# A change to a kernel

A Trainium2 kernel in raw Bass. Each change is traced through the code before it is run; then its result is given, and at the end why.

## The inputs

From the reference program:

~~~python
D_MODEL = 1024
BATCH = 1
SEQ = 512
DEPTH = 1
MIX_WIDTH = D_MODEL
MOBA_WIDTH = MIX_WIDTH // 2
MOBA_HEAD_DIM = 64
MOBA_HEADS = MOBA_WIDTH // MOBA_HEAD_DIM
MOBA_BLOCK = 256
MOBA_TOPK = 3
QUERY_CHUNK = 128
GDN_WIDTH = MIX_WIDTH - MOBA_WIDTH
GDN_HEAD_DIM = 128
GDN_HEADS = GDN_WIDTH // GDN_HEAD_DIM
GDN_CONV = 4
GDN_CHUNK = 64
IN_SPLITS = (MOBA_WIDTH,) * 4 + (GDN_WIDTH,) * 4 + (GDN_HEADS, GDN_HEADS)
IN_WIDTH = sum(IN_SPLITS)
RMS_EPS = 1e-6
NEG_INF = -1e30
A_HEADS = 4
A_DK = 128
A_DV = 128
A_CHUNK = 64
A_QK_W = A_HEADS * A_DK
A_V_W = A_HEADS * A_DV
B_HEADS = 8
B_KV_GROUPS = 2
B_HPG = B_HEADS // B_KV_GROUPS
B_HEAD_DIM = 64
B_Q_W = B_HEADS * B_HEAD_DIM
B_KV_W = B_KV_GROUPS * B_HEAD_DIM
CMP_LEN = 32
CMP_STRIDE = 16
CMP_HIDDEN = 256
SEL_LEN = 64
SEL_TOPK = 16
WINDOW = 512
Q_BLOCK = 128
FORCE_SCORE = 1e4
NEG = -1e30
ROPE_THETA = 500000.0
ROT_DIM = B_HEAD_DIM // 4
D_FF = 4 * D_MODEL
EPS = 1e-6
N_IN = int(sum(IN_SIZES))
def setup_inputs(seed=0):
    out = dict(first_inputs(seed))
    for name, value in second_inputs(seed + 1).items():
        if name != "x":
            out[name + "_2"] = value
    return out
def setup_inputs(seed=0):
    import zlib
    import numpy as np
    out = dict(_drawn_inputs(seed))
    spreads = {}
    factors = {'norm1_g_2': 5.4,
     'lb_param_2': 2.814,
     'hgrn_norm_g_2': 8.0,
     'cmp_pe_k_2': 8.0,
     'cmp_pe_v_2': 38.128,
     'cmp_w1_k_2': 2.87,
     'cmp_w2_k_2': 2.875,
     'norm2_g_2': 14.184,
     'final_g_2': 7.791}
    for name, (base, spread) in spreads.items():
        noise = np.random.default_rng([zlib.crc32(name.encode()), seed]).standard_normal(out[name].shape)
        drawn = base * np.exp(spread * noise) if base else spread * noise
        out[name] = __import__('jax').numpy.asarray(drawn.astype(out[name].dtype))
    for name, factor in factors.items():
        out[name] = (out[name] * factor).astype(out[name].dtype)
    return out
~~~

## The kernel

This version passes the check below. Parts that the changes do not touch are left out, as marked.

~~~python
from contextlib import ExitStack
import numpy as np
import concourse.bass as bass
from concourse import mybir
F32 = mybir.dt.float32
F32R = mybir.dt.float32r
I32 = mybir.dt.int32
ALU = mybir.AluOpType
ACT = mybir.ActivationFunctionType
AX = mybir.AxisListType.X
P = 128
T = 512
NT = T // P
D = 1024
KD = D // P
NC = 512
EPS = 1e-6
# ... lines 18 to 25 left out
UPS = 4
D1_SLABS = 3
Q1_SLABS = 4
O1_SLABS = 2
# ... lines 30 to 32 left out
BR_UNITS = 8
# ... lines 34 to 36 left out
U_DZ = U_D1 + UPS * D1_SLABS
U_Q1 = U_DZ + UPS
U_O1 = U_Q1 + UPS * Q1_SLABS
U_B2 = U_O1 + UPS * O1_SLABS
U_AI = U_B2 + UPS * B2_SLABS
U_Q2 = U_AI + UPS
U_GATE = U_Q2 + UPS * Q2_SLABS
U_BR = U_GATE + UPS * GATE_SLABS
U_O2 = U_BR + BR_UNITS
U_FF = U_O2 + UPS * O2_SLABS
SLAB_D1 = 1
SLAB_DZ = SLAB_D1 + D1_SLABS
SLAB_Q1 = SLAB_DZ + 1
SLAB_O1 = SLAB_Q1 + Q1_SLABS
SLAB_B2 = SLAB_O1 + O1_SLABS
SLAB_AI = SLAB_B2 + B2_SLABS
SLAB_Q2 = SLAB_AI + 1
SLAB_GATE = SLAB_Q2 + Q2_SLABS
# ... lines 55 to 58 left out
U_HALF = UPS * FF1_SLABS + 2 * FF2_UNITS
N_UNITS = U_FF + FF_HALVES * U_HALF
SLAB_END = SLAB_FF + FF_HALVES * SLABS_HALF
RING = 4
# ... lines 63 to 113 left out
def two_blocks(nc, units, consts, params, x, w_ba, norm_post, final_g, positions, pe_kv, w1_kv, w2_kv, out):
# ... lines 115 to 119 left out
    with ctx:
# ... lines 121 to 125 left out
        SMALL = sb("small", [P, 384], F32, 14.5)
# ... lines 127 to 129 left out
        X = sb("residual", [P, NT, D], F32, 48)
        ht_hi = sb("ht_hi", [P, KD, T], F32R, 64)
        ht_lo = sb("ht_lo", [P, KD, T], F32R, 80)
        def const(name):
            a, b = CONST_COLS[name]
            return C[:, a:b]
        def param(name, k=0, n=1):
            a = PARAM_COLS[name][0] + k
            return PAR[:, a:a + n]
        ident = const("ident")
# ... lines 140 to 142 left out
        xn = sb("normalized", [P, NT, D], F32, 160)
# ... lines 144 to 148 left out
        diag = sb("rstd_diagonal", [P, T], F32, 204)
# ... lines 150 to 163 left out
        mixed = sb("mixed", [P, NT, D], F32, 96)
        post_w = sb("norm_post_sb", [P, D], F32, 196)
        acc = [nc.alloc_psum_tensor(f"acc{b}", [P, NC], F32) for b in range(4)]
        aux = [nc.alloc_psum_tensor(f"aux{b}", [P, NC], F32) for b in range(4)]
        consts_in, ident_in, params_in = sem("consts_in"), sem("ident_in"), sem("params_in")
        diag_ready, row_summed, row_ready = sem("diag_ready"), sem("row_summed"), sem("row_ready")
# ... lines 170 to 172 left out
        raw_in = [sem(f"raw_in{j}") for j in range(RING)]
# ... lines 174 to 177 left out
        acc_out = [sem(f"acc_out{b}") for b in range(4)]
        dve = sem("dve_step")
        flipped = sem("flipped")
        flip_hi = sem("flip_hi")
        flip_lo = sem("flip_lo")
# ... lines 183 to 199 left out
        def alone(eng):
            eng.sem_inc(wait_passed, 1)
# ... lines 202 to 206 left out
        def weight_piece(pe, unit, j, b, k0, hi, lo, slab, first, last, tokens_out):
# ... lines 208 to 210 left out
            if first:
                pe.wait_ge(acc_out[b], slab)
            for kk in range(2):
                k = k0 + kk
                cols = slice(b * P, (b + 1) * P)
# ... lines 216 to 233 left out
        def slab_in_pieces(pe, unit, hi, lo, slab, tokens_out, units=UPS):
            at = [0]
            def fill(n):
                for p in range(at[0], min(at[0] + n, 4 * units)):
                    j, b = divmod(p, 4)
                    weight_piece(pe, unit + j, j, b, 2 * j, hi, lo, slab, j == 0, j == units - 1, tokens_out)
                at[0] += n
            return fill
# ... lines 242 to 246 left out
        def flip_chunk(pe, source, k, n):
            if n >= 4:
                pe.wait_ge(flip_lo, n - 3)
                pe.wait_ge(flip_hi, n - 3)
            for t in range(NT):
                done = nc.tensor.transpose(aux[k % 4][:, t * P:(t + 1) * P], source(t, k), ident)
            done.then_inc(flipped, 1)
# ... lines 254 to 256 left out
        def residual_chunk(t, k):
            return X[:, t, k * P:(k + 1) * P]
        def weight_unit(pe, unit, j, hi, lo, slab, tokens_out, count):
            pe.wait_ge(flip_lo, count + 2 * j + 2)
            for b in range(4):
                weight_piece(pe, unit + j, j, b, 2 * j, hi, lo, slab, j == 0, j == UPS - 1, tokens_out)
        def opening_slab(pe, unit, slab, tokens_out, count, chunk_ready, rows):
            for k in range(4):
                chunk_ready(k)
                flip_chunk(pe, residual_chunk, k, count + k)
            pe.wait_ge(flip_lo, count + 2)
            fill = slab_in_pieces(pe, unit, ht_hi, ht_lo, slab, tokens_out)
            for k in range(4, KD):
                fill(1)
                chunk_ready(k)
                flip_chunk(pe, residual_chunk, k, count + k)
            weight_unit(pe, unit, 1, ht_hi, ht_lo, slab, tokens_out, count)
            weight_unit(pe, unit, 2, ht_hi, ht_lo, slab, tokens_out, count)
            pe.wait_ge(flip_lo, count + KD)
            pe.wait_ge(consts_in, 16)
            pe.wait_ge(diag_ready, rows + 1)
            nc.tensor.matmul(aux[0][:], const("ones"), diag[:], start=True, stop=True).then_inc(row_summed, 1)
            weight_unit(pe, unit, 3, ht_hi, ht_lo, slab, tokens_out, count)
        def flip_hi_part(act, hi, chunks, count, weight, first=0):
            for k in range(first, chunks):
                act.wait_ge(flipped, count + k + 1)
                nc.scalar.activation(hi[:, k], aux[k % 4][:], ACT.Copy, scale=weight(k)).then_inc(flip_hi, 1)
        def flip_lo_chunk(eng, hi, lo, k, count, weight):
            eng.wait_ge(flip_hi, count + k + 1)
            nc.vector.scalar_tensor_tensor(out=lo[:, k], in0=aux[k % 4][:], scalar=weight(k),
                                           in1=hi[:, k].bitcast(F32), op0=ALU.mult,
                                           op1=ALU.subtract).then_inc(flip_lo, 1)
        def flip_lo_part(eng, hi, lo, chunks, count, weight):
            for k in range(chunks):
                flip_lo_chunk(eng, hi, lo, k, count, weight)
        FLIP1, FLIP_MIXED = 0, KD
        FLIP2 = FLIP_MIXED + KD
        FLIP_A, FLIP_B = FLIP2 + KD, FLIP2 + KD + 4
        FLIP3 = FLIP_B + 4
        def rsqrt(step, v, y, t):
            step(nc.vector.tensor_scalar(y.bitcast(I32), v.bitcast(I32), -0.5, float(0x5f3759df),
# ... lines 298 to 304 left out
        def rstd_diagonal(step):
            for t in range(NT):
                done = nc.vector.tensor_scalar(diag[:, t * P:(t + 1) * P], ident, rstd[:, t:t + 1], None, ALU.mult)
                if t < NT - 1:
                    step(done)
            done.then_inc(diag_ready, 1)
        def rstd_row(eng, rows):
            eng.wait_ge(row_summed, rows + 1)
            nc.vector.tensor_copy(R[:], aux[0][:]).then_inc(row_ready, 1)
            eng.wait_ge(row_ready, rows + 1)
        def small(a, n):
            return SMALL[:, a:a + n]
        ff_scale = small(348, 4)
        ss, rstd, tmp4 = small(0, 4), small(4, 4), small(8, 4)
# ... lines 319 to 325 stand in the diff
        scored = sem("scored")
        biased = sem("biased")
        probs = sem("probs_ready")
        probs_flipped = sem("probs_flipped")
# ... lines 330 to 339 left out
        def attention_on_tensor(pe, first, steps, B, score, values, fill):
            def scores(n):
# ... lines 342 to 349 left out
                score(n, B.scores[n % B.ring][:, :w], slice(t * P, (t + 1) * P), w).then_inc(scored, 1)
            def flip(n):
# ... lines 352 to 354 left out
                for j in range(n % NT + 1):
                    done = nc.tensor.transpose(B.flips[n % len(B.flips)][:, j * P:(j + 1) * P],
                                               B.pr[:, n % B.ring, j * P:(j + 1) * P], ident)
# ... lines 358 to 377 left out
        def attention_on_scalar(act, first, steps, B, beside):
# ... lines 379 to 383 left out
            for n in range(steps + B.lag):
                if n < steps:
# ... lines 386 to 389 left out
                    nc.scalar.activation(B.pr[:, n % B.ring, :w], B.pr[:, n % B.ring, :w], ACT.Exp,
                                         scale=-1.0, bias=nmin[:, m:m + 1],
# ... lines 392 to 395 left out
        def attention_on_vector(eng, first, steps, B, step, stage, parts, opened, bias, gate, result, beside):
# ... lines 397 to 402 left out
            def negate(n):
# ... lines 404 to 408 left out
                nc.vector.tensor_tensor_reduce(
                    out=B.pr[:, n % B.ring, :w], in0=B.scores[n % B.ring][:, :w], in1=bias(n)[:, T - w:],
                    scale=1.0, scalar=3.0e38, op0=ALU.add, op1=ALU.min,
# ... lines 412 to 442 left out
        on = {n: sem(n) for n in names}
# ... lines 444 to 460 left out
        HB = {n: sb(f"hgrn_{n}", [P, T], F32, 160 + 2 * i) for i, n in enumerate(hn)}
# ... lines 462 to 493 left out
        fin_w = sb("final_sb", [P, D], F32, 192)
        sq4 = sb("half_squares", [P, NC], F32, 196)
        last_y = [small(352 + t, 1) for t in range(NT)]
# ... lines 497 to 521 left out
        def hgrn_head_on_tensor(pe, h, fill):
            KD, KT, QL, KL = (HB[f"{n}{h % 2}"] for n in ("KD", "KT", "QL", "KL"))
# ... lines 524 to 529 left out
            for t in range(NT):
                done = nc.tensor.transpose(aux[0][:, t * P:(t + 1) * P], KL[:, t * P:(t + 1) * P], ident)
# ... lines 532 to 534 left out
            for t in range(NT):
                a, m, z = t * P, t * P + CHUNKS, (t + 1) * P
                qd = PB2[:, h]
                nc.tensor.matmul(aux[1][0:CHUNKS, a:m], KD[:, a:m], qd[:, a:m], start=True, stop=True)
                nc.tensor.matmul(aux[1][0:CHUNKS, m:z], KT[:, a:m], qd[:, m:z], start=True, stop=True)
                done = nc.tensor.matmul(aux[1][CHUNKS:P, m:z], KD[:, m:z], qd[:, m:z], start=True, stop=True)
            done.then_inc(on["h_attn"], 1)
            fill(3)
# ... lines 543 to 549 left out
            fill(3)
# ... lines 551 to 558 left out
                    done = nc.tensor.matmul(o, QL[:, t * P:(t + 1) * P], HB["SS"][:, (t - 1) * P:t * P],
                                            start=False, stop=True)
            done.then_inc(on["h_o"], 1)
            if h >= 2:
                for k in range(3):
# ... lines 564 to 571 stand in the diff
                pe.wait_ge(acc_out[b], SLAB_Q2)
            for h in range(HG):
                hgrn_head_on_tensor(pe, h, slab_in_pieces(pe, h * UPS + U_Q2, ht_hi, ht_lo, h + SLAB_Q2, h >= 2))
            fill = slab_in_pieces(pe, U_GATE, ht_hi, ht_lo, SLAB_GATE, False)
            fill(1)
            pe.wait_ge(on["rot_used"], N_ROPED)
            rotate(pe, aux[0], ROPED[-1])
            fill(10)
            for kv in range(2):
# ... lines 581 to 593 left out
                if kv == 0:
                    fill(4)
# ... lines 596 to 598 left out
                    fill(1)
                    pe.wait_ge(flip_lo, FLIP_A + 2)
            pe.wait_ge(flip_lo, FLIP_A + 4)
# ... lines 602 to 605 left out
            gates = [slab_in_pieces(pe, U_GATE + UPS * n, ht_hi, ht_lo, SLAB_GATE + n, False)
# ... lines 607 to 661 left out
            fill = slab_in_pieces(pe, U_O2 + UPS, mt_hi, mt_lo, SLAB_O2 + 1, True)
            fill(6)
            for k in range(4):
                for t in range(NT):
                    if k == 0:
                        pe.wait_ge(acc_out[t], SLAB_O2 + 1)
# ... lines 668 to 670 left out
            for k in range(4, KD):
                for t in range(NT):
                    if k == 4:
                        pe.wait_ge(acc_out[t], SLAB_O2 + 2)
# ... lines 675 to 679 left out
            for f in range(FF_HALVES):
                if f:
                    with pe.Fori(0, FF1_SLABS) as i:
                        weight_slab(pe, i * UPS + (f * U_HALF + U_FF), ht_hi, ht_lo, i + (f * SLABS_HALF + SLAB_FF), False)
                with pe.Fori(0, FF_HALVES - f) as n:
                    weight_slab(pe, n * FF2_UNITS + (f * U_HALF + U_FF + UPS * FF1_SLABS), ff_hi, ff_lo,
                                n + (f * SLABS_HALF + SLAB_FF + FF1_SLABS), True, units=FF2_UNITS,
                                operand=(on["fflo_s"], f * 16 + 1))
            slab, unit, paired = SLAB_END - 1, N_UNITS - FF2_UNITS, FF2_UNITS - 2
# ... lines 689 to 694 left out
        def hgrn_exps_on_scalar(act, h):
# ... lines 696 to 701 left out
            nc.scalar.activation(HB[f"KD{h % 2}"][:], HB["B"][:], ACT.Exp, scale=-1.0).then_inc(on["h_exps"], 1)
# ... lines 703 to 713 left out
            nc.scalar.activation(HB["SQ"][:], aux[3][:], ACT.Square).then_inc(on["h_oa"], 1)
        def act_second(act):
            act.dma_start(pos[:], positions).then_inc(pos_in, 16)
            flip_hi_part(act, ht_hi, 4, FLIP2, lambda k: param("norm1", k))
            act.wait_ge(on["post_done"], 12)
# ... lines 719 to 725 stand in the diff
                act.wait_ge(acc_out[b], SLAB_AI)
            nc.scalar.activation(PB2[:, 4:8], PB2[:, 4:8], ACT.Tanh, scale=0.5).then_inc(on["h_th"], 1)
            act.wait_ge(on["h_th"], 1)
            act.wait_ge(on["lb_done"], 1)
            for h in range(HG):
                nc.scalar.activation(LF[:, h], PB2[:, 4 + h], ACT.Ln, scale=c1[:, h:h + 1],
                                     bias=c2[:, h:h + 1]).then_inc(on["h_lf"], 1)
            hgrn_exps_on_scalar(act, 0)
            hgrn_exps_on_scalar(act, 1)
            for b in range(4):
                wait_bank(act, b, SLAB_AI, U_AI + UPS - 1)
                nc.scalar.activation(VH[:, b], acc[b][:], ACT.Copy, scale=rstd[:, b:b + 1]).then_inc(acc_out[b], 1)
# ... lines 738 to 744 left out
            for h in range(HG):
# ... lines 746 to 748 left out
                for b in range(4):
                    wait_bank(act, b, h + SLAB_Q2, h * UPS + (U_Q2 + UPS - 1))
                    if h >= 2:
                        nc.scalar.activation(PA2[:, h - 1, b], acc[b][:], ACT.Copy,
                                             scale=rstd[:, b:b + 1]).then_inc(acc_out[b], 1)
                    else:
                        nc.scalar.activation(PB2[:, h * 4 + (8 + b)], acc[b][:], ACT.Copy).then_inc(acc_out[b], 1)
# ... lines 756 to 760 left out
            for b in range(4):
                act.wait_ge(acc_out[b], SLAB_GATE)
# ... lines 763 to 801 left out
            def gates_tanh(n, gate, at):
                for b in range(4):
                    act.wait_ge(acc_out[b], SLAB_GATE + n + 1)
                nc.scalar.activation(gate[:, at:at + 4], gate[:, at:at + 4], ACT.Tanh,
                                     scale=0.5).then_inc(on["gate_tanh"], 1)
# ... lines 807 to 812 left out
            flip_hi_part(act, yb_hi, 4, FLIP_B, lambda k: 1.0)
            with act.Fori(0, 2) as s:
                for b in range(4):
                    act.wait_ge(on["m_merged"], s * 4 + (b + 1))
                    nc.scalar.activation(mt_hi[:, s * 4 + b], gate_b[:, s * 4 + b], ACT.Copy, scale=0.5)\
                        .then_inc(on["mt_hi_s"], 1)
            flip_hi_part(act, ht_hi, KD, FLIP3, lambda k: param("norm2", k))
            for t in range(NT):
                act.wait_ge(acc_out[t], SLAB_FF)
                nc.scalar.activation(xn[:, t], X[:, t], ACT.Square,
                                     accum_out=ss[:, t:t + 1]).then_inc(on["x3_squares"], 1)
            with act.Fori(0, FF_HALVES) as f:
                with act.Fori(0, FF1_SLABS) as i:
                    for b in range(4):
                        act.wait_ge(on["fflo_s"], f * 16 + i * 4 + 1)
                        wait_bank(act, b, f * SLABS_HALF + i + SLAB_FF, f * U_HALF + i * UPS + (U_FF + UPS - 1))
                        nc.scalar.activation(ff_r[:, b], acc[b][:], ACT.Relu).then_inc(acc_out[b], 1)
                    for b in range(4):
# ... lines 831 to 848 stand in the diff
            V = nc.vector
            def mean_root(squares):
                eng.wait_ge(squares, NT)
                step(V.tensor_scalar(ss, ss, 1.0 / D, EPS, ALU.mult, ALU.add))
                rsqrt(step, ss, rstd, tmp4)
            def rotary_tables():
# ... lines 855 to 857 left out
                step(V.tensor_scalar(ang, turns, const("inv_freq"), None, ALU.mult))
                for s, quarter in ((0, 0.25), (1, 0.0)):
                    red = rope[:, s]
                    step(V.tensor_scalar(turns, ang, float(1 / (2 * np.pi)), quarter, ALU.mult, ALU.add))
# ... lines 862 to 864 left out
                    for part in TWO_PI_PARTS[1:]:
                        step(V.scalar_tensor_tensor(out=red, in0=turns, scalar=-float(part), in1=red,
                                                    op0=ALU.mult, op1=ALU.add))
                    if s == 0:
                        step(V.tensor_scalar(red, red, float(np.pi / 2), None, ALU.add))
                    done = V.tensor_scalar(red, red, 3.1415925, -3.1415925, ALU.min, ALU.max)
# ... lines 871 to 882 stand in the diff
                    wait_bank(eng, b, i + SLAB_B2, i * UPS + (U_B2 + UPS - 1))
                    V.tensor_tensor(PB2[:, i * 4 + b], acc[b][:], R[:], ALU.mult).then_inc(acc_out[b], 1)
            feature_slab_out(0)
            V.tensor_tensor(c1, param("lb", 0, 4), param("lb", 4, 4), ALU.subtract).then_inc(on["lb_in"], 1)
# ... lines 887 to 893 left out
            for b in range(4):
                eng.wait_ge(acc_out[b], SLAB_AI)
# ... lines 896 to 907 left out
            def hgrn_gates_on_vector(h):
                B, E, KD, KT, QL, KL = HB["B"], HB["E"], *(HB[f"{n}{h % 2}"] for n in ("KD", "KT", "QL", "KL"))
# ... lines 910 to 940 left out
            def hgrn_head_on_vector(h):
# ... lines 942 to 962 left out
                V.tensor_reduce(heads(h_ss)[:, :, one], HB["SQ"][:].rearrange("p (t d) -> p t d", t=NT),
                                AX, ALU.add).then_inc(on["h_summed"], 1)
            hgrn_gates_on_vector(0)
            hgrn_gates_on_vector(1)
            for h in range(HG):
# ... lines 968 to 974 left out
                if h == 2:
                    for b in range(4):
                        eng.wait_ge(acc_out[b], SLAB_Q2 + 2)
# ... lines 978 to 1012 left out
            def scale_gate(n, b, gate, at):
                wait_bank(eng, b, SLAB_GATE + n, U_GATE + UPS * n + UPS - 1)
                V.tensor_tensor(gate[:, at + b], acc[b][:], R[:], ALU.mult).then_inc(acc_out[b], 1)
# ... lines 1016 to 1076 left out
            def branch_a_out(s, b):
# ... lines 1078 to 1081 left out
                V.scalar_tensor_tensor(out=chunk, in0=chunk, scalar=1.0, in1=acc[b][:], op0=ALU.add,
                                       op1=ALU.mult).then_inc(acc_out[b], 1)
# ... lines 1084 to 1109 left out
            with eng.Fori(0, 2) as s:
                for b in range(4):
                    both = gate_b[:, s * 4 + b]
                    wait_bank(eng, b, s + (SLAB_BR + 2), s * 2 + (U_BR + 5))
                    V.scalar_tensor_tensor(out=TM[:, b % 2], in0=both, scalar=1.0, in1=acc[b][:], op0=ALU.add,
                                           op1=ALU.mult).then_inc(acc_out[b], 1)
                    eng.wait_ge(acc_out[b], s + (SLAB_BR + 3))
# ... lines 1117 to 1120 left out
            def add_to_residual(slab, last_unit, n, scale=None):
                for b in range(4):
                    wait_bank(eng, b, slab, last_unit)
                    cols = X[:, b, n * NC:(n + 1) * NC] if isinstance(n, int) else X[:, b, bass.ts(n, NC)]
                    if scale is None:
                        V.tensor_tensor(cols, cols, acc[b][:], ALU.add).then_inc(acc_out[b], 1)
                    else:
                        V.scalar_tensor_tensor(out=cols, in0=acc[b][:], scalar=scale[:, b:b + 1], in1=cols,
                                               op0=ALU.mult, op1=ALU.add).then_inc(acc_out[b], 1)
            for i in range(O2_SLABS):
                add_to_residual(i + SLAB_O2, i * UPS + (U_O2 + UPS - 1), i)
                for k in range(4 * i, 4 * i + 4):
                    flip_lo_chunk(eng, ht_hi, ht_lo, k, FLIP3, lambda k: param("norm2", k))
            mean_root(on["x3_squares"])
            step(V.tensor_tensor(ff_scale, rstd, rstd, ALU.mult))
            for f in range(FF_HALVES):
                with eng.Fori(0, FF1_SLABS) as i:
                    for b in range(4):
                        eng.wait_ge(acc_out[b], f * SLABS_HALF + i + (SLAB_FF + 1))
                        V.tensor_tensor(ff_s[:, b], ff_r[:, b], ff_r[:, b], ALU.mult).then_inc(on["square_s"], 1)
                    for b in range(4):
                        eng.wait_ge(on["ffhi_s"], f * 16 + i * 4 + (b + 1))
                        V.tensor_tensor(ff_lo[:, i * 4 + b], ff_s[:, b], ff_hi[:, i * 4 + b].bitcast(F32),
                                        ALU.subtract).then_inc(on["fflo_s"], 1)
                with eng.Fori(0, FF_HALVES - f) as n:
# ... lines 1146 to 1154 stand in the diff
            new = slice(NC, D)
            def add_half(t):
# ... lines 1157 to 1182 stand in the diff
                sp.wait_ge(on["final_s"], t + 1)
                sp.wait_ge(on["final_n"], t + 1)
                sp.dma_start(rows[:, t], xn[:, t]).then_inc(stored, 16)
            sp.wait_ge(stored, 16 * NT)
        block = ctx.enter_context(nc.Block())
        @block.sync
        def _(sp):
            rows = x.rearrange("(t p) d -> p t d", p=P)
            def columns_in(q):
                cols = slice(q * 2 * P, (q + 1) * 2 * P)
                sp.dma_start(X[:, :, cols], rows[:, :, cols]).then_inc(x_in[q], 16)
            def unit_in(j):
                sp.dma_start(raw[:, j].rearrange("p k n -> p (k n)"), units[j]).then_inc(raw_in[j], 16)
# ... lines 1196 to 1201 left out
            sp.wait_ge(x_in[2], 16)
            unit_in(2)
            sp.wait_ge(x_in[3], 16)
            sp.dma_start(C[:, P:], consts[:, P:]).then_inc(consts_in, 16)
            unit_in(3)
            sp.dma_start(wba[:].rearrange("p k n -> p (k n)"), w_ba).then_inc(small_in, 16)
            keys_first = U_O1 // RING + 1
            def units_in(first, last):
                with sp.Fori(first, last) as i:
                    for j in range(RING):
                        sp.wait_ge(w_split, i * RING + (j - RING + 1))
                        sp.dma_start(raw[:, j].rearrange("p k n -> p (k n)"),
                                     units[i * RING + j]).then_inc(raw_in[j], 16)
            units_in(1, keys_first)
            for pair in range(4):
                sp.wait_ge(on["k_split_1"], pair + 1)
                turned = others_turned if pair else first_turned
                sp.dma_start(kt1[0:DH, pair].bitcast(F32), ks1[DH:P, pair].bitcast(F32)).then_inc(turned, 16)
                sp.dma_start(kt1[DH:P, pair].bitcast(F32), ks1[0:DH, pair].bitcast(F32)).then_inc(turned, 16)
            units_in(keys_first, N_UNITS // RING)
            sp_rest(sp)
        @block.gpsimd
        def _(pool):
            def split(unit, i, j, reused, pieces):
# ... lines 1226 to 1232 left out
                if pieces == 1:
                    done = nc.gpsimd.tensor_tensor(w_lo[:, slot], raw[:, j], w_hi[:, slot].bitcast(F32), ALU.subtract)
                else:
                    for kk in range(2):
                        for first in (0, NC // 2):
                            cols = slice(first, first + NC // 2)
# ... lines 1239 to 1244 stand in the diff
                    pool.wait_ge(biased, MOBA + NT * (head + 1))
                    nc.gpsimd.tensor_scalar(bias[:], bias[:], 0.25, None, ALU.mult).then_inc(alibi_scaled, 1)
                    t = head - 2
                    if t >= 0:
                        if t == 0:
                            pool.wait_ge(on["go_rs_ready"], 1)
                        nc.gpsimd.tensor_tensor(GO[:, t], GO[:, t], spread(go_rs[:, t * HG:(t + 1) * HG], DG),
                                                ALU.mult).then_inc(on["go_scaled"], 1)
                        pool.wait_ge(on["go_scaled"], t + 1)
                        nc.gpsimd.tensor_tensor(DZ[:, t], DZ[:, t], GO[:, t].rearrange("p h d -> p (h d)"),
# ... lines 1255 to 1265 stand in the diff
                for h in range(HG):
                    done = nc.tensor.matmul(bank[:, h * P:(h + 1) * P], left(h), right(h), start=start, stop=stop)
                return done
            pe.wait_ge(on["tg_ready"], n + 1)
            nc.tensor.matmul(aux[0][:], const("ones"), G["TG"][:], start=True, stop=True)
            nc.tensor.matmul(aux[1][:], const("ones"), G["IB"][:], start=True, stop=True).then_inc(on["row_sums"], 1)
            fill(1)
# ... lines 1273 to 1276 left out
            fill(5)
            pe.wait_ge(on["u0"], n + 1)
            for h in range(HG):
                done = nc.tensor.transpose(aux[0][:, h * P:(h + 1) * P], G["U"][:, h], ident)
            done.then_inc(on["t0"], 1)
            fill(1)
            pe.wait_ge(on["t0_out"], n + 1)
            for m in range(6):
# ... lines 1285 to 1289 left out
                fill(1)
# ... lines 1291 to 1298 left out
            fill(1)
# ... lines 1300 to 1315 left out
        def _(pe):
            for count in (*acc_ready, scored):
                pe.sem_inc(count, 1)
# ... lines 1319 to 1329 left out
            fill = slab_in_pieces(pe, U_DZ, ht_hi, ht_lo, SLAB_DZ, True)
# ... lines 1331 to 1347 left out
            nc.tensor.matmul(aux[2][:, 16:32], const("ones"), gcol, start=True,
                             stop=True).then_inc(on["gate_cols"], 1)
            fill(2)
            pe.wait_ge(on["gate_done"], 1)
            for by_token in (False, True):
                with pe.Fori(2 * by_token, 2 * by_token + 2) as n:
                    fill = slab_in_pieces(pe, n * UPS + U_Q1, ht_hi, ht_lo, n + SLAB_Q1, by_token)
                    delta_tile_on_tensor(pe, n, fill)
            for b in range(4):
                pe.wait_ge(acc_out[b], SLAB_O1)
# ... lines 1358 to 1374 left out
        def delta_tile_on_scalar(act, n):
# ... lines 1376 to 1385 left out
            nc.scalar.activation(G["WN"][:], aux[0][:], ACT.Copy, scale=-1.0).then_inc(on["wn_out"], 1)
# ... lines 1387 to 1389 left out
        def _(act):
            for count in (*acc_out, on["conv_silu"]):
                act.sem_inc(count, 1)
# ... lines 1393 to 1398 left out
            for t in range(NT):
                nc.scalar.activation(xn[:, t], X[:, t], ACT.Square,
                                     accum_out=ss[:, t:t + 1]).then_inc(on["x_squares"], 1)
# ... lines 1402 to 1411 left out
            nc.scalar.activation(heads(beta), bv[:, :, 0:4], ACT.Tanh, scale=0.5).then_inc(on["ba_tanh"], 1)
            nc.scalar.activation(nega, param("a_log", 0, HG), ACT.Exp).then_inc(on["ba_tanh"], 1)
            nc.scalar.activation(t32[:, 0:16], t32[:, 0:16], ACT.Exp, scale=-1.0).then_inc(on["ba_exps"], 1)
            act.wait_ge(on["ba_exps"], 1)
            nc.scalar.activation(t32[:, 16:32], t32[:, 0:16], ACT.Ln, bias=1.0).then_inc(on["sp_log"], 1)
# ... lines 1417 to 1427 left out
            for b in range(4):
                wait_bank(act, b, SLAB_DZ, U_DZ + UPS - 1)
                nc.scalar.activation(DZ[:, b], acc[b][:], ACT.Silu, scale=rstd[:, b:b + 1]).then_inc(acc_out[b], 1)
# ... lines 1431 to 1435 left out
            def tile_on_scalar(n, by_token):
                delta_tile_on_scalar(act, n)
                for b in range(4):
                    wait_bank(act, b, n + SLAB_Q1, n * UPS + (U_Q1 + UPS - 1))
                    if by_token:
                        nc.scalar.activation(PA[:, n + -2, b], acc[b][:], ACT.Copy,
                                             scale=rstd[:, b:b + 1]).then_inc(acc_out[b], 1)
                    else:
                        nc.scalar.activation(PB[:, n * 4 + (12 + b)], acc[b][:], ACT.Copy).then_inc(acc_out[b], 1)
# ... lines 1445 to 1452 left out
            for b in range(4):
                act.wait_ge(acc_out[b], SLAB_O1)
            nc.scalar.activation(Z1, Z1, ACT.Silu).then_inc(on["z_silu"], 1)
            nc.scalar.activation(small(364, 1), rstd[:, 0:1], ACT.Exp, scale=0.0)
            squares_of_tile(NT - 1)
            act.wait_ge(on["o_out"], NT + 1)
# ... lines 1459 to 1470 stand in the diff
            step = Steps(eng, dve)
            for count in (values_used, on["g_reduced"], on["o_out"], on["rot_used"], on["h_summed"],
                          on["mt_lo_s"], on["fflo_s"]):
                eng.sem_inc(count, 1)
            V = nc.vector
            def row_norm(squares, n, width):
                step(V.tensor_scalar(ss, ss, 1.0 / width, EPS, ALU.mult, ALU.add))
                rsqrt(step, ss, rstd, tmp4)
            eng.wait_ge(params_in, 16)
            for k in range(4):
                flip_lo_chunk(eng, ht_hi, ht_lo, k, FLIP1, lambda k: param("norm_pre", k))
            eng.wait_ge(on["x_squares"], NT)
            row_norm(ss, NT, D)
            eng.wait_ge(ident_in, 16)
            rstd_diagonal(step)
            for k in range(4, KD):
                flip_lo_chunk(eng, ht_hi, ht_lo, k, FLIP1, lambda k: param("norm_pre", k))
# ... lines 1488 to 1496 left out
            for i in step.loop(3, 12):
                for b in range(4):
                    wait_bank(eng, b, i + SLAB_D1, i * UPS + (U_D1 + UPS - 1))
                    V.tensor_tensor(PB[:, i * 4 + b], acc[b][:], R[:], ALU.mult).then_inc(acc_out[b], 1)
                for b in range(4):
                    eng.wait_ge(acc_out[b], i + (SLAB_D1 + 1))
# ... lines 1503 to 1537 left out
            for n in range(8):
                eng.wait_ge(on["g_copy"] if n < 4 else on["g_square"], n + 1 if n < 4 else n - 3)
                V.tensor_reduce(sums[:, n // 4, :, n % 4], sq[:], AX, ALU.add).then_inc(on["g_reduced"], 1)
# ... lines 1541 to 1556 left out
            def delta_tile_on_vector(n, beside, after_solved, last):
# ... lines 1558 to 1570 left out
                V.tensor_tensor(G["U"][:], each_head(ident), G["MA0"][:], ALU.subtract).then_inc(on["u0"], 1)
# ... lines 1572 to 1632 left out
            for b in range(4):
                eng.wait_ge(acc_out[b], SLAB_Q1 + 2)
            def open_attention(n):
# ... lines 1636 to 1641 left out
                step(V.tensor_copy(alibi[0][:], const("alibi")))
                step(V.tensor_scalar(alibi[1][:], const("alibi"), 0.5, None, ALU.mult))
# ... lines 1644 to 1649 left out
            def beside(n):
                if n == 2:
                    squares_summed(NT - 1, slice((NT - 1) * HG, NT * HG))
                if n == 3:
                    eng.wait_ge(on["z_silu"], 1)
                if n == 5:
                    step(V.tensor_scalar(go_ss, go_ss, 1.0 / DG, EPS, ALU.mult, ALU.add))
                    rsqrt(step, go_ss, go_rs, t32[:, 0:16])
                    eng.sem_inc(on["go_rs_ready"], 1)
            attention_on_vector(eng, MOBA, STEPS, moba_banks, step, moba_stage, 5, 5, moba_bias, None,
# ... lines 1660 to 1683 stand in the diff
    import concourse.bacc as bacc
    from concourse.bass_utils import run_bass_kernel_spmd
    a = {k: np.asarray(v) for k, v in inputs.items()}
    w, w2 = a["w_in"][0], a["w_in_2"][0]
    q2 = w2[:, 2048:2560].reshape(D, 2, 4, DH).transpose(0, 2, 1, 3).reshape(D, NC)
    kv = w2[:, 2560:3328]
    gate = w2[:, 3352:5400]
    at = lambda m, *starts: [m[:, c:c + NC] for c in starts]
    slabs = at(w, 2048, 2560, 3072, 3584, 0, 512, 1024, 1536)
    slabs += at(a["w_out"][0], 0, NC)
# ... lines 1694 to 1697 left out
    slabs += at(gate, 0, NC, D, D + NC)
    slabs += at(a["w_br_a_2"][0], 0, NC) + at(a["w_br_b_2"][0], 0, NC)
    slabs += [a["w_out_2"][0][:, n:n + NC] for n in (0, NC)]
    for f in range(FF_HALVES):
        half = slice(f * FF // 2, (f + 1) * FF // 2)
        slabs += [a["w_ff1_2"][0][:, half][:, i * NC:(i + 1) * NC] for i in range(FF1_SLABS)]
        slabs += [a["w_ff2_2"][0][half, n:n + NC] for n in (0, NC)]
# ... lines 1705 to 1709 left out
    put("norm1", by_partition(a["norm1_g_2"][0]))
# ... lines 1711 to 1741 left out
~~~

## The check

Each version is built for the chip and then run in the instruction-level simulator with its race detector on. The run must end, and the outputs must be finite and agree with the reference within bounds. A version can fail by a data race, a semaphore race, a deadlock, NaN or inf, wrong values, a read of memory that it has not written, or a refusal by the build. The simulator fills memory that was never written with NaN and refuses most reads of bytes that still belong to an earlier tile.

## Change 1, to the kernel above

~~~diff
--- before.py
+++ after.py
@@ -319,7 +319,7 @@
         beta, gcol, ba, rkq, ssq = small(16, 16), small(32, 16), small(48, 32), small(80, 32), small(112, 32)
         eg, egl, dl, c_bk = small(144, 16), small(160, 16), small(176, 16), small(192, 16)
         c_kbg, c_kdec, c_rq = small(208, 16), small(224, 16), small(240, 16)
-        half_ss = small(340, 8)
+        half_ss, eps_col, deviation = small(340, 8), small(365, 1), small(366, 4)
         go_ss, go_rs, t32, nega = small(272, 16), small(288, 16), small(304, 32), small(336, 4)
         nmin, psum_, rs8 = small(0, 16), small(48, 16), small(80, 16)
         q_staged = sem("q_staged")
@@ -564,8 +564,36 @@
                     rotate(pe, aux[k], ROPED[3 * (h - 2) + k])
             fill(6)
         def pe_second(pe):
-            opening_slab(pe, U_B2, SLAB_B2, False, FLIP2,
-                         lambda k: pe.wait_ge(on["post_done"], (4, 8, 12, 12)[k // 2]), 1)
+            pe.wait_ge(flip_hi, FLIP2 - 2)
+            pe.wait_ge(flip_lo, FLIP2 - 2)
+            for t in range(NT):
+                pe.wait_ge(on["post_done"], t + 1)
+                for k in range(2):
+                    done = nc.tensor.transpose(aux[k][:, t * P:(t + 1) * P], residual_chunk(t, k), ident)
+                    if t == NT - 1:
+                        done.then_inc(flipped, 1)
+            fill = slab_in_pieces(pe, U_B2, ht_hi, ht_lo, SLAB_B2, False)
+            pe.wait_ge(flip_lo, FLIP2 + 2)
+            fill(2)
+            pe.wait_ge(on["post_done"], 2 * NT)
+            flip_chunk(pe, residual_chunk, 2, FLIP2 + 2)
+            flip_chunk(pe, residual_chunk, 3, FLIP2 + 3)
+            fill(2)
+            pe.wait_ge(on["post_done"], 3 * NT)
+            flip_chunk(pe, residual_chunk, 4, FLIP2 + 4)
+            flip_chunk(pe, residual_chunk, 5, FLIP2 + 5)
+            pe.wait_ge(flip_lo, FLIP2 + 4)
+            for k in (6, 7):
+                fill(1)
+                flip_chunk(pe, residual_chunk, k, FLIP2 + k)
+            fill(2)
+            pe.wait_ge(flip_lo, FLIP2 + 6)
+            fill(4)
+            pe.wait_ge(flip_lo, FLIP2 + 8)
+            fill(1)
+            pe.wait_ge(diag_ready, 2)
+            nc.tensor.matmul(aux[0][:], const("ones"), diag[:], start=True, stop=True).then_inc(row_summed, 1)
+            fill(3)
             weight_slab(pe, U_B2 + UPS, ht_hi, ht_lo, SLAB_B2 + 1, False)
             weight_slab(pe, U_AI, ht_hi, ht_lo, SLAB_AI, True)
             for b in range(4):
@@ -719,7 +747,14 @@
             for t in range(NT):
                 nc.scalar.activation(xn[:, t], X[:, t], ACT.Square,
                                      accum_out=ss[:, t:t + 1]).then_inc(on["x2_squares"], 1)
-            flip_hi_part(act, ht_hi, KD, FLIP2, lambda k: param("norm1", k), first=4)
+                if t == 1:
+                    flip_hi_part(act, ht_hi, 6, FLIP2, lambda k: param("norm1", k), first=4)
+                if t == 2:
+                    flip_hi_part(act, ht_hi, 7, FLIP2, lambda k: param("norm1", k), first=6)
+            flip_hi_part(act, ht_hi, KD, FLIP2, lambda k: param("norm1", k), first=7)
+            act.wait_ge(on["x2_squares"], NT)
+            nc.scalar.activation(deviation, ss, ACT.Sqrt, scale=1.0 / D,
+                                 bias=eps_col).then_inc(on["x2_squares"], 1)
             act.wait_ge(on["lb_in"], 1)
             nc.scalar.activation(c1, c1, ACT.Tanh, scale=0.5).then_inc(on["lb_tanh"], 1)
             for b in range(4):
@@ -831,18 +866,24 @@
                         act.wait_ge(on["square_s"], f * 16 + i * 4 + (b + 1))
                         nc.scalar.activation(ff_hi[:, i * 4 + b], ff_s[:, b], ACT.Copy).then_inc(on["ffhi_s"], 1)
             act.dma_start(fin_w[:], final_g).then_inc(fin_in, 16)
+            nc.scalar.activation(small(364, 1), rstd[:, 0:1], ACT.Sqrt, scale=0.0)
             def squares_of_half(n, t):
                 act.wait_ge(acc_out[t], SLAB_END - 1 + n)
                 nc.scalar.activation(sq4[:], X[:, t, n * NC:(n + 1) * NC], ACT.Square,
                                      accum_out=half_ss[:, 4 * n + t:4 * n + t + 1]).then_inc(on["x4_squares"], 1)
-                act.wait_ge(on["x4_squares"], n * NT + t + 1)
-            for t in range(NT):
-                squares_of_half(0, t)
-            for t in range(NT):
-                squares_of_half(1, t)
+                act.wait_ge(on["x4_squares"], n * (NT + t) + t + 1)
+            def first_half_scaled(t):
                 act.wait_ge(on["last_scale"], t + 1)
                 nc.scalar.activation(xn[:, t, 0:NC], xn[:, t, 0:NC], ACT.Copy,
                                      scale=last_y[t]).then_inc(on["final_s"], 1)
+            for t in range(NT):
+                squares_of_half(0, t)
+            for t in range(NT):
+                squares_of_half(1, t)
+                nc.scalar.activation(deviation[:, t:t + 1], half_ss[:, 4 + t:5 + t], ACT.Sqrt, scale=1.0 / D,
+                                     bias=half_ss[:, t:t + 1]).then_inc(on["x4_squares"], 1)
+                if t:
+                    first_half_scaled(t - 1)
         TWO_PI_PARTS = (6.28125, 2029.0 / 2 ** 20, 2 * np.pi - 6.28125 - 2029.0 / 2 ** 20)
         ROUND = 1.5 * 2 ** 23
         def dve_second(eng, step):
@@ -871,12 +912,11 @@
                     if s == 0:
                         step(done)
                 done.then_inc(on["trig_in"], 1)
-            for k in range(2, 4):
+            for k in range(2, KD):
                 flip_lo_chunk(eng, ht_hi, ht_lo, k, FLIP2, lambda k: param("norm1", k))
-            mean_root(on["x2_squares"])
+            eng.wait_ge(on["x2_squares"], NT + 1)
+            step(V.reciprocal(rstd, deviation))
             rstd_diagonal(step)
-            for k in range(4, KD):
-                flip_lo_chunk(eng, ht_hi, ht_lo, k, FLIP2, lambda k: param("norm1", k))
             rstd_row(eng, 1)
             def feature_slab_out(i):
                 for b in range(4):
@@ -1146,9 +1186,8 @@
                     add_to_residual(f * SLABS_HALF + n + (SLAB_FF + FF1_SLABS),
                                     f * U_HALF + n * FF2_UNITS + (U_FF + UPS * FF1_SLABS + FF2_UNITS - 1), n, ff_scale)
             eng.wait_ge(fin_in, 16)
-            step(V.tensor_scalar(fin_w[:], fin_w[:], -1.0 / 8192, None, ALU.mult))
             eng.wait_ge(on["x4_squares"], NT)
-            step(V.tensor_scalar(half_ss[:, 0:4], half_ss[:, 0:4], D * EPS, None, ALU.add))
+            step(V.tensor_scalar(half_ss[:, 0:4], half_ss[:, 0:4], 1.0 / D, EPS, ALU.mult, ALU.add))
             for t in range(NT):
                 eng.wait_ge(acc_out[t], SLAB_END - 1)
                 step(V.tensor_tensor(xn[:, t, 0:NC], X[:, t, 0:NC], fin_w[:, 0:NC], ALU.mult))
@@ -1157,26 +1196,19 @@
                 wait_bank(eng, t, SLAB_END - 1, N_UNITS - 1)
                 V.scalar_tensor_tensor(out=X[:, t, new], in0=acc[t][:], scalar=ff_scale[:, t:t + 1], in1=X[:, t, new],
                                        op0=ALU.mult, op1=ALU.add).then_inc(acc_out[t], 1)
-            def root(t):
-                v, h, y = ss[:, t:t + 1], tmp4[:, t:t + 1], last_y[t]
-                eng.wait_ge(on["x4_squares"], NT + t + 1)
-                step(V.tensor_scalar(v, half_ss[:, t:t + 1], half_ss[:, 4 + t:5 + t], 1.0 / D, ALU.add, ALU.mult))
-                step(V.tensor_scalar(y.bitcast(I32), v.bitcast(I32), -0.5, float(0x5f3759df),
-                                     ALU.mult, ALU.add))
-                for three in (3.0, 12.0, 768.0):
-                    step(V.scalar_tensor_tensor(out=h, in0=v, scalar=y, in1=y, op0=ALU.mult, op1=ALU.mult))
-                    done = V.scalar_tensor_tensor(out=y, in0=h, scalar=-three, in1=y, op0=ALU.add, op1=ALU.mult)
-                    if three < 768.0:
-                        step(done)
-                done.then_inc(on["last_scale"], 1)
-            add_half(0)
-            for t in range(NT):
-                root(t)
-                if t < NT - 1:
-                    add_half(t + 1)
+            def scaled(t):
+                eng.wait_ge(on["x4_squares"], NT + 2 * t + 2)
+                V.reciprocal(last_y[t], deviation[:, t:t + 1]).then_inc(on["last_scale"], 1)
                 eng.wait_ge(on["last_scale"], t + 1)
                 V.scalar_tensor_tensor(out=xn[:, t, new], in0=X[:, t, new], scalar=last_y[t], in1=fin_w[:, new],
                                        op0=ALU.mult, op1=ALU.mult).then_inc(on["final_n"], 1)
+            for t in range(NT):
+                add_half(t)
+                if t:
+                    scaled(t - 1)
+            scaled(NT - 1)
+            step(V.tensor_scalar(xn[:, NT - 1, 0:NC], xn[:, NT - 1, 0:NC], last_y[NT - 1], None, ALU.mult))
+            eng.sem_inc(on["final_s"], 1)
         def sp_rest(sp):
             rows = out.rearrange("(t p) d -> p t d", p=P)
             for t in range(NT):
@@ -1239,6 +1271,8 @@
                             done = nc.gpsimd.tensor_tensor(w_lo[:, slot, kk, cols], raw[:, j, kk, cols],
                                                            w_hi[:, slot, kk, cols].bitcast(F32), ALU.subtract)
                 done.then_inc(w_split, 1)
+            def after_mid_norm():
+                pool.wait_ge(on["post_done"], NT)
             def beside_attention():
                 for head in range(H1 - 2):
                     bias = alibi[head % 2]
@@ -1255,11 +1289,14 @@
                                                 ALU.mult).then_inc(on["go_done"], 1)
             for j in range(RING):
                 split(j, 0, j, j >= PARTS, 1)
-            for first, last, pieces in ((UPS, U_O1, 4), (U_O1, U_O1 + RING, 4), (U_O1 + RING, U_O2, 4), (U_O2, N_UNITS, 1)):
+            for first, last, pieces in ((UPS, U_O1, 4), (U_O1, U_O1 + RING, 4), (U_O1 + RING, U_B2, 4), (U_B2, U_B2 + RING, 4),
+                                          (U_B2 + RING, U_O2, 4), (U_O2, N_UNITS, 1)):
                 with pool.Fori(first // RING, last // RING) as i:
                     for j in range(RING):
                         if first == U_O1 and j == PARTS:
                             beside_attention()
+                        if first == U_B2 and j == 1:
+                            after_mid_norm()
                         split(i * RING + j, i, j, True, pieces)
         def delta_tile_on_tensor(pe, n, fill):
             def per_head(bank, left, right, start=True, stop=True):
@@ -1459,12 +1496,18 @@
             act.dma_start(post_w[:], norm_post).then_inc(post_in, 16)
             attention_on_scalar(act, MOBA, STEPS, moba_banks, lambda n: None)
             flip_hi_part(act, ht_hi, KD, FLIP_MIXED, lambda k: param("gdn_norm") if k >= 4 else 1.0)
+            nc.scalar.activation(small(364, 1), rstd[:, 0:1], ACT.Sqrt, scale=0.0)
             for n in range(O1_SLABS):
                 for b in range(4):
                     wait_bank(act, b, n + SLAB_O1, n * UPS + (U_O1 + UPS - 1))
                     nc.scalar.activation(xn[:, b, n * NC:(n + 1) * NC], acc[b][:], ACT.Square,
                                          accum_out=half_ss[:, 4 * n + b:4 * n + b + 1])\
                         .then_inc(on["mixed_squares"], 1)
+                    if n:
+                        act.wait_ge(acc_out[3], SLAB_O1 + 1)
+                        act.wait_ge(on["mixed_squares"], 4 + 2 * b + 1)
+                        nc.scalar.activation(deviation[:, b:b + 1], half_ss[:, 4 + b:5 + b], ACT.Sqrt, scale=1.0 / D,
+                                             bias=half_ss[:, b:b + 1]).then_inc(on["mixed_squares"], 1)
             act_second(act)
         @block.vector
         def _(eng):
@@ -1660,24 +1703,28 @@
                                 lambda n: Z1[:, n % NT, n // NT * DH:(n // NT + 1) * DH], beside)
             flip_lo_part(eng, ht_hi, ht_lo, KD, FLIP_MIXED, lambda k: param("gdn_norm") if k >= 4 else 1.0)
             eng.wait_ge(post_in, 16)
-            for n in range(O1_SLABS):
-                cols = slice(n * NC, (n + 1) * NC)
-                for b in range(4):
-                    eng.wait_ge(on["mixed_squares"], 4 * n + b + 1)
-                    V.tensor_tensor(mixed[:, b, cols], acc[b][:], post_w[:, cols], ALU.mult)\
-                        .then_inc(acc_out[b], 1)
-            step(V.tensor_reduce(ss, half_ss.rearrange("p (n t) -> p t n", n=2), AX, ALU.add))
-            row_norm(ss, NT, D)
-            for first, last in ((0, 256), (256, 512), (512, 1024)):
+            step(V.memset(eps_col, EPS))
+            for b in range(4):
+                eng.wait_ge(on["mixed_squares"], b + 1)
+                if b == 3:
+                    step(V.tensor_scalar(half_ss[:, 0:4], half_ss[:, 0:4], 1.0 / D, EPS, ALU.mult, ALU.add))
+                V.tensor_tensor(mixed[:, b, 0:NC], acc[b][:], post_w[:, 0:NC], ALU.mult).then_inc(acc_out[b], 1)
+            def residual_part(t, first, last):
+                V.scalar_tensor_tensor(out=X[:, t, first:last], in0=mixed[:, t, first:last], scalar=rstd[:, t:t + 1],
+                                       in1=X[:, t, first:last], op0=ALU.mult,
+                                       op1=ALU.add).then_inc(on["post_done"], 1)
+            for t in range(NT):
+                eng.wait_ge(on["mixed_squares"], 4 + 2 * t + 1)
+                step(V.tensor_tensor(mixed[:, t, NC:], acc[t][:], post_w[:, NC:], ALU.mult))
+                eng.wait_ge(on["mixed_squares"], 4 + 2 * t + 2)
+                V.reciprocal(rstd[:, t:t + 1], deviation[:, t:t + 1]).then_inc(acc_out[t], 1)
+                eng.wait_ge(acc_out[t], SLAB_B2)
+                residual_part(t, 0, 256)
+            for k in range(2):
+                flip_lo_chunk(eng, ht_hi, ht_lo, k, FLIP2, lambda k: param("norm1", k))
+            for first, last in ((256, 512), (512, 1024)):
                 for t in range(NT):
-                    if first == 0:
-                        eng.wait_ge(acc_out[t], SLAB_B2)
-                    V.scalar_tensor_tensor(out=X[:, t, first:last], in0=mixed[:, t, first:last], scalar=rstd[:, t:t + 1],
-                                           in1=X[:, t, first:last], op0=ALU.mult,
-                                           op1=ALU.add).then_inc(on["post_done"], 1)
-                if first == 256:
-                    for k in range(2):
-                        flip_lo_chunk(eng, ht_hi, ht_lo, k, FLIP2, lambda k: param("norm1", k))
+                    residual_part(t, first, last)
             eng.wait_ge(on["post_done"], 12)
             dve_second(eng, step)
 def kernel(**inputs):
~~~

### Trace

1. The diff in order.
 - SMALL gains `eps_col` (column 365) and `deviation` (366-369), inside 384 columns.
 - `pe_second` replaces `opening_slab` with a hand-ordered flip and fill sequence (aux 0-3, `flipped`, `post_done`, `row_summed`).
 - `act_second` interleaves `flip_hi_part` with the squares and adds a Sqrt that increments `x2_squares` a fifth time.
 - The ACT tail adds a dummy Sqrt to column 364, per-row Sqrts on `x4_squares`, and `first_half_scaled` one row late, for rows 0-2 only.
 - `dve_second` takes rstd by reciprocal and runs the low parts 2-7 together.
 - The DVE tail drops `root`, uses `scaled`, and does the first half of row 3 itself with `eng.sem_inc(on["final_s"], 1)`.
 - GpSimd adds one wait on `post_done` in the U_B2 ring.
 - The ACT O1 loop adds Sqrts into `deviation`, and DVE reorders the mixed norm.

2. O1 on ACT and DVE: can the two wait on each other? For n=0 ACT gives `mixed_squares` 1..4. DVE scales `half_ss[:, 0:4]` at b=3 after seeing 4, inside `step`, then increments `acc_out[3]` to SLAB_O1+1. For n=1, b=0, ACT squares (5), waits for that `acc_out[3]`, waits for 5, and takes Sqrt (6). DVE waits for 4+2t+1 = 5, then 6. At b=3 the numbers are 11 and 12. The bias read therefore follows the scaling, and `accum_out` is read only after its own completion. No cycle.

3. Values there: deviation = sqrt(half1/D + half0/D + EPS), and the reciprocal is rstd. `acc_out[t]` is incremented by the reciprocal, after `step` has completed the mixed multiply that reads `acc[t]`. It reaches SLAB_O1+2 = SLAB_B2, which `residual_part` awaits. Both the reciprocal and the second mixed half are thus done before use. Closed.

4. `eps_col`: DVE writes it by a stepped memset before any `post_done` increment. ACT reads it after `post_done` 12. `deviation` is overwritten there after all four mixed reciprocals, which the same 12 covers.

5. PE opening. At t=0..3 the transposes for chunks 0 and 1 go into `aux[0]` and `aux[1]` after `post_done` 1..4; only t=3 increments `flipped`, to FLIP2+1 and +2. The earlier users of these banks are chunks FLIP2-4 and FLIP2-3, read out by `flip_lo` FLIP2-2. The Trainium skill's TensorE page states that matmuls complete in program order, so the last increment covers the row.

6. Does a fill use a chunk too early? Fills are 2+2 (unit 0, chunks 0-1, after +2), then 1+1+2 (unit 1, after +4), 4 (unit 2, after +6), 1+3 (unit 3, after +8): 16 pieces in all. The row-sum matmul into `aux[0]` follows `flip_lo` +8, so chunk 4 has left that bank. Closed.

7. ACT interleave: after squares 0 and 1 it does chunks 4, 5; after 2, chunk 6; after 3, chunk 7. PE flips 4 and 5 after `post_done` 12 with banks freed by low parts 0 and 1; chunk 6 needs low part 2, which DVE issues before awaiting anything on `x2_squares`. The DVE wait for NT+1 = 5 comes after low part 7, and ACT's Sqrt is behind chunk 7's high part. No cycle.

8. GpSimd: the wait for `post_done` 4 stands after split 0 of U_B2. The residual needs only O1 units, already split, so it can be met. The increments come from DVE alone.

9. Tail counters. `squares_of_half(0, t)` waits for t+1. For n=1 it waits n*(NT+t)+t+1 = 5, 7, 9, 11, with the Sqrts giving 6, 8, 10, 12. DVE's `scaled(t)` waits 4+2t+2 = 6, 8, 10, 12. Does the Sqrt bias read a scaled first half? ACT waits for `acc_out[t]` = SLAB_END, which `add_half(t)` gives after the stepped scaling. Closed. Removing the -1/8192 factor matches removal of the rsqrt that carried it.

10. `final_s`: who increments it, and in what order? ACT's `first_half_scaled(0..2)` gives three, at loop trips t=1, 2, 3. DVE gives the fourth by `sem_inc` after `scaled(3)` and a stepped multiply. SP awaits `final_s` t+1 for each row. So the wait for 3 must mean row 2's copy by ACT.

11. Is DVE's increment held behind ACT's third? At trip 3 ACT issues square, Sqrt (`x4_squares` 12), then `first_half_scaled(2)`, whose wait for `last_scale` 3 follows from `scaled(2)`. DVE's `scaled(3)` needs only `x4_squares` 12, given by the Sqrt ahead of ACT's last copy. It then waits on its own `last_scale` 4 and on `step`. Nothing on DVE awaits `final_s` or anything after that copy.

12. After count 12, therefore, ACT's copy of `xn[:, 2, 0:NC]` and DVE's reciprocal, two 512-column operations and `sem_inc` run unordered. With `final_s` at 2, DVE's increment could make it 3, so `sp.wait_ge(on["final_s"], 3)` can be met by either. The `final_n` 3 wait does not help: `scaled(2)` gives it before. The store of row 2 could then read a half still being written. The Trainium skill's overview page says engines run in parallel and synchronise only through semaphores, and none is present here. DVE's longer path makes the wrong order unlikely in time, but does not order it.

13. Weighing: the opening, mixed norm and GpSimd changes close. The remaining fault is the shared `final_s`, whose third count can come from two engines with no ordering. The value would probably be right in a timed run, but a race detector would be expected to report the ambiguous wait. The forecast is a semaphore race.

Verdict before the run: it fails with a semaphore race (chance of passing: 17 in 100).

### Result

The version failed with a semaphore race.

~~~text
SemaphoreRace: DVE (I-10061) increments semaphore 239:final_s from 3 to 4 and is not ordered after SP (I-278)'s wait for it >= 3, which can be met by Activation (I-7319) (incremented it to 3) and also by this update: on hardware the wait may pass after either.
~~~

## Trying a fix

Step 12 found this fault. The DVE update I-10061 is `eng.sem_inc(on["final_s"], 1)`; SP's wait I-278 for 3 should mean Activation's I-7319, the copy of row 2. The repair orders DVE's increment after that third one.

~~~diff
--- before.py
+++ after.py
@@ -1209,4 +1209,5 @@
             scaled(NT - 1)
             step(V.tensor_scalar(xn[:, NT - 1, 0:NC], xn[:, NT - 1, 0:NC], last_y[NT - 1], None, ALU.mult))
+            eng.wait_ge(on["final_s"], NT - 1)
             eng.sem_inc(on["final_s"], 1)
         def sp_rest(sp):
~~~

Only ACT can supply the first three counts, so DVE's fourth now follows all the increments that SP's waits for 1, 2 and 3 count. ACT's row 2 copy needs `last_scale` 3, which DVE gave in `scaled(2)`, so the new wait closes no cycle. No total changes. What remains is a fault elsewhere that this race hid, such as a value outside the bounds; that seems the smaller chance. Chance of passing: 88 in 100.

The patched version passed the check.

The patched version passed, which bears out the forecast. The patch cures the fault: DVE's increment now follows all three ACT increments, the third of which it could have overtaken, and the wait adds no more order than that. It keeps the whole change, and SP's store of row 3 already came after its wait for 3. The patched version was not run on a chip.

## Why change 1 failed

The rule, from the message and the settled behaviour of counting waits: an increment that a wait did not count, but by which it can also be met in place of a counted one, must be ordered after that wait or after the increments that the wait counted. DVE's had neither order.

In the kernel before the change all four `final_s` increments came from ACT. On a chip the store of row 2 could read `xn[:, 2, 0:NC]` too early, since engines are ordered only by semaphores, as the Trainium skill's overview states; the wrong order is unlikely in time (not run).

The trace in hindsight. The forecast before the first run was right. Steps 10 to 12 decided it, and they hold: two engines raise `final_s`, DVE is released by the Sqrt ahead of ACT's last copy, and the `final_n` wait does not help. The doubts over deadlock and values that steps 2, 7 and 9 weighed are settled in the simulator by the pass of the patched version, which leaves those lines as the change wrote them.

To carry over. When work moves to another engine that then raises the same counting semaphore, check for each wait that does not count its increment, but can also be met by it, that the increment is ordered after that wait, or after the increments which that wait counts, since such a wait cannot tell which engine raised it.
